# A change to a kernel

A Trainium2 kernel in raw Bass. Each change is traced through the code before it is run; then its result is given, and at the end why.

## The inputs

From the reference program:

~~~python
D_MODEL = 1024
BATCH = 1
SEQ = 256
DEPTH = 4
DEC_BATCH = 8
DEC_SEQ = 1
PAST_LEN = 2048
PAGE_SIZE = 128
N_MIXERS = 3
D_FF = 4 * D_MODEL
RMS_EPS = 1e-6
NEG_BIG = -1e30
GDN_HEADS = 8
GDN_DK = D_MODEL // GDN_HEADS
GDN_DV = D_MODEL // GDN_HEADS
GDN_KEY = GDN_HEADS * GDN_DK
GDN_VAL = GDN_HEADS * GDN_DV
GDN_CONV_CH = 2 * GDN_KEY + GDN_VAL
GDN_IN = GDN_CONV_CH + GDN_VAL + 2 * GDN_HEADS
CONV_W = 4
GDN_CHUNK = 64
ML_HEADS = 4
ML_DV = D_MODEL // ML_HEADS
ML_DK = ML_DV // 2
ML_IN = ML_HEADS * (2 * ML_DK + ML_DV) + D_MODEL + 2 * ML_HEADS
ML_CHUNK = 64
GATE_CAP = 15.0
RW_HEAD = 64
RW_HEADS = D_MODEL // RW_HEAD
RW_DECAY_LORA = 64
RW_A_LORA = 64
RW_GATE_LORA = 160
RW_GN_EPS = 64e-5
N_GDN_LAYERS = (DEPTH + 2) // 3
N_MLSTM_LAYERS = (DEPTH + 1) // 3
N_RWKV_LAYERS = DEPTH // 3
kernel_name = "hybrid_gdn_mlstm_rwkv7_decode_step"
~~~

The reference program's inputs, by name, type and shape:

~~~text
x_prompt: float32 [1, 256, 1024]
x_sample: float32 [8, 1, 1024]
state_gdn_conv: float32 [2, 8, 3, 3072]
state_gdn_S: float32 [2, 8, 8, 128, 128]
state_mlstm_C: float32 [1, 8, 4, 128, 256]
state_mlstm_n: float32 [1, 8, 4, 128]
state_mlstm_m: float32 [1, 8, 4]
state_rwkv_shift: float32 [1, 8, 1024]
state_rwkv_S: float32 [1, 8, 16, 64, 64]
norm_mix: float32 [4, 1024]
norm_ffn: float32 [4, 1024]
norm_final: float32 [1024]
gdn_w_in: float32 [2, 1024, 4112]
gdn_conv_w: float32 [2, 3072, 4]
gdn_a_log: float32 [2, 8]
gdn_dt_bias: float32 [2, 8]
gdn_norm_w: float32 [2, 128]
gdn_w_out: float32 [2, 1024, 1024]
ml_w_in: float32 [1, 1024, 3080]
ml_b_if: float32 [1, 8]
ml_norm_w: float32 [1, 1024]
ml_w_out: float32 [1, 1024, 1024]
rw_mu: float32 [1, 6, 1024]
rw_w_rkv: float32 [1, 3, 1024, 1024]
rw_w_o: float32 [1, 1024, 1024]
rw_w0: float32 [1, 1024]
rw_w1: float32 [1, 1024, 64]
rw_w2: float32 [1, 64, 1024]
rw_a0: float32 [1, 1024]
rw_a1: float32 [1, 1024, 64]
rw_a2: float32 [1, 64, 1024]
rw_g1: float32 [1, 1024, 160]
rw_g2: float32 [1, 160, 1024]
rw_k_k: float32 [1, 1024]
rw_k_a: float32 [1, 1024]
rw_r_k: float32 [1, 16, 64]
rw_lnx_w: float32 [1, 1024]
rw_lnx_b: float32 [1, 1024]
ffn_w1: float32 [4, 1024, 4096]
ffn_w2: float32 [4, 4096, 1024]
~~~

## The kernel

This version passes the check below. Parts that the changes do not touch are left out, as marked.

~~~python
import concourse.bass as bass
from concourse import mybir
from contextlib import ExitStack
import math
F32 = mybir.dt.float32
F32R = mybir.dt.float32r
ALU = mybir.AluOpType
ACT = mybir.ActivationFunctionType
AX = mybir.AxisListType
P = 128
D = 1024
KT = D // P
SEQ = 256
# ... lines 14 to 20 left out
RH = 16
# ... lines 22 to 27 left out
HD = 64
# ... lines 29 to 44 left out
    def seen(self, sem, n=1):
        self.waited[sem] = self.waited.get(sem, 0) + n
        return self.waited[sem]
    def up(self, sem, n=1):
        self.given[sem] = self.given.get(sem, 0) + n
        return n
    def own(self, sem):
        return self.given.get(sem, 0)
    def expect(self, sem, n=1):
        self.handed[sem] = self.handed.get(sem, 0) + n
        return self.handed[sem]
# ... lines 56 to 59 left out
def hybrid_trunk(nc, a, o):
    ctx = ExitStack()
    with ctx:
# ... lines 63 to 83 left out
        tri = sb("tri", [P, 6, 8, P])
# ... lines 85 to 107 left out
        halves = (slice(0, HD), slice(HD, P))
# ... lines 109 to 143 left out
        rt_ev = semaphore("rt_ev")
# ... lines 145 to 174 left out
        rk_ev = semaphore("rk_ev")
# ... lines 176 to 187 left out
        mrow_ok = semaphore("mrow_ok")
# ... lines 189 to 193 left out
        ar_ok = semaphore("ar_ok")
# ... lines 195 to 208 left out
        mvv_ev = semaphore("mvv_ev")
# ... lines 210 to 213 left out
        xj_ok = semaphore("xj_ok")
        conv_ev = cum_ev
        g_ok = ar_ok
# ... lines 217 to 222 left out
        mg_ok = ar_ok
# ... lines 224 to 226 left out
        mqk_ev = mvv_ev
# ... lines 228 to 273 left out
        mvv_mm = semaphore("mvv_mm")
# ... lines 275 to 290 left out
        mop_mm = mvv_mm
# ... lines 292 to 330 left out
        qs_ok = semaphore("qs_ok")
# ... lines 332 to 342 left out
        kT_mm = mvv_mm
# ... lines 344 to 352 left out
        ssq_ok = qs_ok
# ... lines 354 to 364 left out
        def A(i, n=1):
            return acts[:, 8 * i:8 * (i + n), :]
# ... lines 367 to 405 left out
        NP = RH // 2
        stf = st[:].rearrange("p a b -> p (a b)")
        rS = stf[:, 0:NP * NS * HD].rearrange("p (q s k) -> p q s k", q=NP, s=NS)
        xj = [A(7), A(3)]
# ... lines 410 to 412 left out
        EN = vkf.rearrange("p (q t) -> p q t", q=NP)
        rST = stf[:, 4 * D:8 * D].rearrange("p (q m n) -> p q m n", q=NP, m=4)
        lwt = trif[:, 4 * D:6 * D].rearrange("p (q c n) -> p q c n", q=NP, c=2)
        pend = cols[:].rearrange("p a b -> p (a b)")[:, 0:4 * NP].rearrange("p (q c) -> p q c", q=NP)
# ... lines 417 to 438 left out
        kd = rt(192).rearrange("p (i n) -> p i n", i=3)
        V4 = rt(256).rearrange("p (i q m b h) -> p i q m b h", i=2, q=NP, m=4, b=2)
        Wc = rt(64).rearrange("p (q m h) -> p q m h", q=NP, m=4)
# ... lines 442 to 445 left out
        CS = rt(512).rearrange("p (c q i h s) -> p c q i h s", c=2, q=NP, i=2, h=2)
        RTS = rt(128).rearrange("p (g n) -> p g n", g=2)
        selb = rt(NS)
        ws = rt(64)
# ... lines 450 to 455 left out
        SW_BANK, DOT_BANK, CT_BANKS, MVV_BANK = 4, 5, (6, 6), 7
# ... lines 457 to 467 left out
        MVM, krow_m, vrow_m = (nc.alloc_sbuf_tensor_at(n, [P, w], F32R, offset=place["tri"] + 4 * at)
                               for n, w, at in (("mvm", NS * 2 * P, 0), ("krow_m", P, 3520), ("vrow_m", 2 * P, 3648)))
# ... lines 470 to 539 left out
        def state_stores(i):
            return 16 * (0, GH, GH, GH + NP, 2 * GH + NP)[i + 1]
# ... lines 542 to 544 left out
        def _(sp):
# ... lines 546 to 548 left out
            for n, (copies, _) in enumerate(units):
                if n == last_back + RING:
                    for q in range(NP):
# ... lines 552 to 559 left out
                            sp.dma_start(o["gdn_S_s"][j, :, h].rearrange("s k v -> k s v"),
                                         st[:].rearrange("p (s h) d -> p h s d", h=GH)[:, h]).then_inc(ss_out, 16)
                if n >= RING:
                    used, value = units[n - RING][1]
                    sp.wait_ge(used, value)
                for copy in copies:
                    dst, src = copy(ring[:, n % RING])
                    sp.dma_start(dst, src).then_inc(w_in[n % RING], 16)
        @block.tensor
        def _(pe):
            count = Counts()
            last_read = {}
            def mm(out, lhsT, rhs, start=True, stop=True):
                return nc.tensor.matmul(out, lhsT, rhs, start=start, stop=stop)
            def tp(out, in_):
                n = in_.shape[0]
                return nc.tensor.transpose(out, in_, ident[0:n, 0:n])
            def norm(sq, summed=0):
                b = 7
                pe.wait_ge(*last_read[b])
                if summed:
                    pe.wait_ge(ssq_ok, count.seen(ssq_ok))
                    last = mm(ps[b][:, 0:T], ones[:], sq[:, 0, :], True, summed == KT)
                    count.seen(sq_ok, summed)
                for k in range(summed, KT):
                    pe.wait_ge(sq_ok, count.seen(sq_ok))
                    last = mm(ps[b][:, 0:T], ones[:], sq[:, k, :], k == 0, k == KT - 1)
                last.then_inc(ms_mm, count.up(ms_mm))
                last_read[b] = ms_ev, count.expect(ms_ev)
            def linear(src, n_cols, evac, ready, hooks=()):
                for u in range(n_cols // UNIT):
                    n = count.units
                    pe.wait_ge(w_in[n % RING], 16 * wloads[n])
                    for t in range(UT):
                        b = count.tiles % 8
                        pe.wait_ge(*last_read[b])
                        for k in range(KT):
                            if ready and u == 0 and t == 0:
                                pe.wait_ge(ready, count.seen(ready))
                            last = mm(ps[b][:, 0:T], ring[:, n % RING, k, t * P:(t + 1) * P], src(k), k == 0, k == KT - 1)
# ... lines 600 to 605 stand in the diff
            def split_linear(hi, lo, n_cols, evac, ready, kch=1, hooks=(), banks=8):
                for u in range(n_cols // UNIT):
                    for kc in range(kch):
                        for t in range(UT):
                            b = (count.tiles + t) % 8 if kch > 1 else count.tiles % banks
                            if kc == 0:
                                pe.wait_ge(*last_read[b])
                            pe.wait_ge(wlo_ok, count.parts + 1)
                            w_hi, w_lo = (parts[count.parts][3][:, count.parts % SPLITS, i] for i in range(2))
                            for k in range(KT):
                                if u == 0 and t == 0:
                                    pe.wait_ge(ready, count.seen(ready))
                                x_hi, x_lo = hi[:, kc * KT + k, :], lo[:, kc * KT + k, :]
                                mm(ps[b][:, 0:T], w_hi[:, k, :], x_hi, kc == 0 and k == 0, False)
                                mm(ps[b][:, 0:T], w_hi[:, k, :], x_lo, False, False)
                                last = mm(ps[b][:, 0:T], w_lo[:, k, :], x_hi, False, kc == kch - 1 and k == KT - 1)
                            if kc < kch - 1:
                                last.then_inc(w_part, count.up(w_part))
                            else:
                                last.then_inc(lin_rdy, count.up(lin_rdy))
                                done = evac(UT * u + t) if banks < 8 else evac
                                last_read[b] = done, count.expect(done)
                            count.parts += 1
                            if kch == 1:
                                count.tiles += 1
                            if t == 0 and u + 0.5 in hooks:
                                hooks[u + 0.5]()
                        count.units += 1
                    if kch > 1:
                        count.tiles += UT
                    if u in hooks:
                        hooks[u]()
            def invert64(fill, x_, m_, z_, px_):
                for l in range(LEVELS64):
                    for h in range(2):
                        pe.wait_ge(lm_ok, count.seen(lm_ok))
                        b = h
                        pe.wait_ge(*last_read[b])
                        if l:
                            pe.wait_ge(Q_ev, count.seen(Q_ev))
# ... lines 646 to 654 left out
                    for h in range(2):
# ... lines 656 to 659 left out
                        for m in range(8 * h, 8 * h + 8):
                            at = slice((m % 8) * HD, (m % 8 + 1) * HD)
# ... lines 662 to 672 left out
            def gdn(j):
# ... lines 674 to 732 left out
                def gram(c, b):
                    pe.wait_ge(*last_read[b])
                    tok = slice(c * HD, (c + 1) * HD)
# ... lines 736 to 767 left out
                split_linear(gdn_hi, mixer_lo, 4 * D, lambda n: taps_ok if n < 24 else gdn_ev, hnl_ok, banks=4,
                             hooks={3: log_decays_to_columns, 5: cumulate_decays, 11: sum_squares, 13: decay_exponents,
                                    14: query_exponents, 15: grams})
                def sample_products():
# ... lines 772 to 775 left out
                    for g in range(2):
                        cut = slice(g * P, (g + 1) * P)
                        for jj in range(4):
                            mm(ps[b][32 * jj:32 * jj + 32, cut], vv[:, 4 * g + jj, :], ident[:], True, False)
                        for s in range(NS):
                            for jj in range(4):
                                h = 4 * g + jj
                                mm(ps[b][32 * jj:32 * jj + 16, cut], statio[:, h, s, :], st[:, s * GH + h, :], False, s == NS - 1)
# ... lines 784 to 795 left out
                def token_major(c):
                    tok = slice(c * HD, (c + 1) * HD)
# ... lines 798 to 819 left out
                def outer_products(n):
                    h, _, *banks = OUTER[n]
                    g, r = h // 4, slice(32 * (h % 4), 32 * (h % 4) + 32)
# ... lines 823 to 868 left out
                def query_state(c):
                    b = 6 + c % 2
                    pe.wait_ge(*last_read[b])
                    tok = slice(c * HD, (c + 1) * HD)
                    for hh in range(4):
                        cut = slice(hh * P, (hh + 1) * P)
                        for g, r in enumerate(halves):
                            mm(ps[b][r, cut], QS[:, 4 * g + hh, tok], S6[c][:, 4 * g + hh, :], hh == 0, False)
                def scores(c):
# ... lines 878 to 880 left out
                    for hh in range(4):
                        cut = slice(hh * P, (hh + 1) * P)
                        for g, r in enumerate(halves):
                            last = mm(ps[b][r, cut], QK6[r, 4 * c + hh, :], VK[r, c, hh, :], c == 0, c == 0 or hh == 3)
# ... lines 885 to 913 left out
                for c in range(1, 4):
# ... lines 915 to 924 left out
                    if c == 1:
                        pe.wait_ge(qs_ok, count.seen(qs_ok, 4))
# ... lines 927 to 949 left out
                linear(lambda k: A(4)[:, k, :], D, x_upd, None)
            def mlstm(j):
# ... lines 952 to 1029 left out
                def outer_products(h, q, b):
# ... lines 1031 to 1033 left out
                    r = slice(32 * h, 32 * h + 32)
# ... lines 1035 to 1039 left out
                split_linear(mlstm_hi, mixer_lo, 3 * D, lambda n: ml_ev, hnl_ok, banks=4,
                             hooks={3: gates_to_columns, 5: cumulate_forget, 8.5: sample_gates, 8: sample_rows,
# ... lines 1042 to 1121 left out
                linear(lambda k: A(4)[:, k, :], D, x_upd, mo_ok)
            def rwkv(j):
# ... lines 1124 to 1144 left out
                for i in range(4):
                    if i == 2:
                        w = unit_in()
                    cut = (slice(0, 64), slice(64, 128), slice(0, 128), slice(128, 160))[i]
                    b = 3 + i
                    pe.wait_ge(*last_read[b])
                    for k in range(KT):
                        if i < 3:
                            pe.wait_ge(xj_ok, count.seen(xj_ok))
                        last = mm(ps[b][0:cut.stop - cut.start, 0:T], w[:, k, cut], xj[i % 2 if i < 3 else 0][:, k, :],
# ... lines 1155 to 1157 left out
                def back(parts, base, tiles=range(KT)):
                    for t in tiles:
# ... lines 1160 to 1166 left out
                        last_read[b] = rk_ev, count.expect(rk_ev)
# ... lines 1168 to 1171 left out
                def decays_to_rows():
                    pe.wait_ge(rk_ev, KT)
# ... lines 1174 to 1185 left out
                        pe.wait_ge(*last_read[b])
                        for m in range(4):
                            last = mm(ps[b][:, m * P:(m + 1) * P], lwt[:, 2 * q + m // 2, m % 2, :], up64[:])
                        last.then_inc(rcum_mm, count.up(rcum_mm))
                        last_read[b] = cum_ev, count.expect(cum_ev)
                def sum_key_squares(q0):
                    for q in range(q0, q0 + 4):
                        pe.wait_ge(kksq_ok, count.seen(kksq_ok))
                        b = KK_BANKS[q]
                        pe.wait_ge(*last_read[b])
                        mm(ps[b][:, 0:T], pair[:], hn[:, q, :]).then_inc(kk_mm, count.up(kk_mm))
                        last_read[b] = kk_act, count.expect(kk_act)
                def states_to_keys(q0):
                    if not q0:
                        pe.wait_ge(rS_in, count.seen(rS_in, 16 * NS))
                    for q in range(q0, q0 + 4):
                        b = RST_BANKS[q]
                        pe.wait_ge(*last_read[b])
                        for m in range(4):
                            last = tp(ps[b][:, m * P:(m + 1) * P], rS[:, q, 2 * m:2 * m + 2, :].rearrange("p s k -> p (s k)"))
                        last.then_inc(rt_mm, count.up(rt_mm))
                        last_read[b] = rt_ev, count.expect(rt_ev)
                def to_rows(c_):
                    b = CT_BANKS[c_]
                    pe.wait_ge(*last_read[b])
                    for g in range(2):
                        last = tp(ps[b][:, g * P:(g + 1) * P], CS[:, c_, 4 * g:4 * g + 4].rearrange("p q i h s -> p (q i h s)"))
                    last.then_inc(ct_mm, count.up(ct_mm))
                    last_read[b] = ct_ev, count.expect(ct_ev)
                def sample_vectors():
                    pe.wait_ge(kd_ok, count.seen(kd_ok))
                    b = SW_BANK
                    pe.wait_ge(*last_read[b])
                    mm(ps[b][:, 0:192], swapm, kd.rearrange("p i n -> p (i n)")).then_inc(sw_mm, count.up(sw_mm))
                    last_read[b] = sw_ev, count.expect(sw_ev)
                    pe.wait_ge(dp_ok, count.seen(dp_ok))
                    b = DOT_BANK
                    pe.wait_ge(*last_read[b])
                    mm(ps[b][:, 0:P], pair[:], dots[:, 0:2].rearrange("p i n -> p (i n)")).then_inc(
                        dot_mm, count.up(dot_mm))
# ... lines 1226 to 1247 stand in the diff
                pe.wait_ge(cs1_ok, count.seen(cs1_ok))
                to_rows(1)
                back([(P, 0, lo[2]), (32, D, lo[3])], w, range(4, KT))
                def gram(src, n, c, b):
                    pe.wait_ge(*last_read[b])
                    tok = slice(c * HD, (c + 1) * HD)
                    for qq in range(4):
                        q = 4 * n + qq
                        for r in halves:
                            out = ps[b][r, :].rearrange("p (a h i) -> p a h i", a=2, h=4)[:, :, qq, :]
                            last = mm(out, A(src)[r, q, tok], acts[r, q:q + 49:48, tok])
                    last.then_inc(rg_mm, count.up(rg_mm))
                    last_read[b] = rg_ev, count.expect(rg_ev)
                def token_major(src, n, cs, b):
                    pe.wait_ge(*last_read[b])
                    for i, c in enumerate(cs):
                        for qq in range(4):
                            for r in halves:
                                last = mm(ps[b][r, (4 * i + qq) * HD:(4 * i + qq + 1) * HD],
                                          A(src)[r, 4 * n + qq, c * HD:(c + 1) * HD], ids[r, :])
                    last.then_inc(rT_mm, count.up(rT_mm))
                    last_read[b] = rT_ev, count.expect(rT_ev)
                def sample_update(q):
                    b = 6 + q % 2
                    if q == 0:
                        pe.wait_ge(mvb_ok, count.seen(mvb_ok))
                        pe.wait_ge(ct_ev, count.seen(ct_ev, 2))
                    if q % 2 == 0:
                        pe.wait_ge(qs_ok, count.seen(qs_ok))
                    pe.wait_ge(*last_read[b])
                    r_ = slice(32 * (q % 4), 32 * (q % 4) + 32)
                    for m in range(4):
                        mm(ps[b][:, m * P:(m + 1) * P], rST[:, q, m, :], ident[:], m == 0, False)
                    mm(ps[b][:], RT[r_, 1, q // 4, :], MV[q // 4][r_].rearrange("p s k -> p (s k)"), False, True).then_inc(
                        rt_mm, count.up(rt_mm))
                    last_read[b] = su_ev, count.expect(su_ev)
                def bonus(q):
                    if q == 0:
                        pe.wait_ge(bon_ok, count.seen(bon_ok, NP))
                    b = 6 + q % 2
                    pe.wait_ge(*last_read[b])
                    mm(ps[b][:, 0:T], pair[:], hn[:, q, :]).then_inc(gn3_mm, count.up(gn3_mm))
                    last_read[b] = gn3_ev, count.expect(gn3_ev)
# ... lines 1291 to 1297 stand in the diff
                        sample_update(n)
                    elif n < 12:
                        gram(1, 0, n - 8, b)
                    elif n < 18:
                        token_major((2, 5, 1)[(n - 12) // 2], 0, (2 * (n % 2), 2 * (n % 2) + 1), b)
                    elif n < 22:
                        gram(5, 1, n - 18, b)
                    elif n < 28:
                        token_major((2, 5, 1)[(n - 22) // 2], 1, (2 * (n % 2), 2 * (n % 2) + 1), b)
                    else:
                        gram(1, 1, n - 28, b)
                invert64({at: lambda n=n: (first_fill(2 * n), first_fill(2 * n + 1)) for n, at in enumerate(PLACES)},
                         RX, RM, RZ[0], RPX)
                def new_sums(n, c, b):
                    pe.wait_ge(*last_read[b])
                    for qq in range(4):
                        at = slice(qq * HD, (qq + 1) * HD)
                        for r in halves:
                            last = mm(ps[b][r, at], RKAK[n][r, 1, 4 * c + qq, :], RV[n][r, c, qq, :], True, c == 0)
                        if c:
                            for r in halves:
                                last = mm(ps[b][r, at], A(6)[r, 4 * n + qq, c * HD:(c + 1) * HD], RS[c % 2][r, qq, :], False, True)
                    last.then_inc(h_mm, count.up(h_mm))
                    last_read[b] = h_ev, count.expect(h_ev)
                def solved(n, c, b):
                    pe.wait_ge(h_ev, count.seen(h_ev))
                    pe.wait_ge(*last_read[b])
                    for qq in range(4):
                        for r in halves:
                            last = mm(ps[b][r, qq * HD:(qq + 1) * HD], RZ[n][r, 4 * c + qq, :], rbuf[r, qq, :])
                    last.then_inc(h_mm, count.up(h_mm))
                    last_read[b] = h_ev, count.expect(h_ev)
                def new_state(n, c, b):
                    pe.wait_ge(h_ev, count.seen(h_ev))
                    pe.wait_ge(*last_read[b])
                    for qq in range(4):
                        at = slice(qq * HD, (qq + 1) * HD)
                        for r in halves:
                            mm(ps[b][r, at], RB[n][r, c, qq, :], ubuf[r, qq, :], True, False)
                        for r in halves:
                            last = mm(ps[b][r, at], RK[n][r, c, qq, :], RV[n][r, c, qq, :], False, True)
                    last.then_inc(g_mm, count.up(g_mm))
                    last_read[b] = s0_ok, count.expect(s0_ok)
                def outputs(n, c, b):
                    pe.wait_ge(*last_read[b])
                    for qq in range(4):
                        at = slice(qq * HD, (qq + 1) * HD)
# ... lines 1345 to 1404 left out
                for q in range(4, NP + 1):
                    if q < NP:
# ... lines 1407 to 1411 left out
                linear(lambda k: A(4)[:, k, :], D, x_upd, go_ok)
# ... lines 1413 to 1426 left out
            for i in range(DEPTH):
                norm(squares if i else A(7), KT - 2)
                (gdn, mlstm, rwkv)[i % 3](i // 3)
                split_linear(hn_split[:, 0], hn_split[:, 1], FF, relu_ev, hnl_ok, hooks={1: lambda: norm(A(7), KT)})
# ... lines 1431 to 1443 left out
        def _(ac):
# ... lines 1445 to 1511 left out
            def gdn(j):
# ... lines 1513 to 1522 left out
                gates = (slice(0, GH), slice(32, 32 + GH))
# ... lines 1524 to 1639 left out
            def mlstm(j):
# ... lines 1641 to 1656 left out
                for n in range(24):
# ... lines 1658 to 1662 left out
                    if n == 14:
                        ac.wait_ge(mrow_ok, count.seen(mrow_ok))
# ... lines 1665 to 1695 left out
                def scaled_rows(h):
                    two = slice(2 * h, 2 * h + 2)
# ... lines 1698 to 1719 left out
            def rwkv(j):
# ... lines 1721 to 1728 left out
                def tile(dst, n, f=ACT.Copy, bias=None):
                    count.tiles += 1
                    ac.wait_ge(lin_rdy, count.tiles)
                    act(A(dst)[:, n, :], ps[(count.tiles - 1) % 8][:, 0:T], f,
                        bias=0.0 if bias is None else vec2[:, bias + n:bias + n + 1]).then_inc(rk_ev, count.up(rk_ev))
# ... lines 1734 to 1738 left out
                def key_squares(q0):
                    for q in range(q0, q0 + 4):
                        ac.wait_ge(kkr_ok, count.seen(kkr_ok))
                        act(hn[:, q, :], A(6)[:, q, :], ACT.Square).then_inc(kksq_ok, count.up(kksq_ok))
                def key_norms(q0):
                    for q in range(q0, q0 + 4):
# ... lines 1745 to 1749 left out
                def states_to_keys(q0):
                    for q in range(q0, q0 + 4):
                        ac.wait_ge(rt_mm, count.seen(rt_mm))
                        act(rST[:, q], ps[RST_BANKS[q]][:].rearrange("p (m n) -> p m n", m=4), ACT.Copy).then_inc(
                            rt_ev, count.up(rt_ev))
                for n in range(KT):
# ... lines 1756 to 1761 left out
                    elif n == 5:
                        for q in range(4):
                            ac.wait_ge(rcum_mm, count.seen(rcum_mm))
                            v = ps[CUM_BANKS[q]][:].rearrange("p (a t) -> p a t", a=2)
                            act(EN[:, 2 * q:2 * q + 2], v, ACT.Exp, scale=W_SCALE)
                            act(A(4)[:, 2 * q:2 * q + 2, 0:SEQ], v, ACT.Exp, scale=-W_SCALE).then_inc(cum_ev, count.up(cum_ev))
                        act(ws.rearrange("p (q s) -> p q s", q=NP), A(4)[:, :, SEQ:T], ACT.Exp, scale=-W_SCALE).then_inc(
# ... lines 1769 to 1859 left out
                for q in range(4, NP + 1):
                    if q < NP:
# ... lines 1862 to 1891 left out
        def _(dv):
# ... lines 1893 to 1901 left out
            def copy(out, in_):
                return nc.vector.tensor_copy(out, in_)
# ... lines 1904 to 1968 left out
            def invert64(fill, x_, m_, z_):
                for l in range(LEVELS64):
# ... lines 1971 to 1973 left out
                    for h in range(2):
                        eight = slice(8 * h, 8 * h + 8)
# ... lines 1976 to 1990 left out
            def gdn(j):
                def conv_states():
                    for h in range(2):
                        dv.wait_ge(conv_T, count.seen(conv_T))
                        copy(swin[:, 12 * h:12 * h + 12, :, 0:3],
# ... lines 1996 to 2009 left out
                ga, gb = slice(0, GH), slice(32, 32 + GH)
# ... lines 2011 to 2023 left out
                def sample_conv(a0, a1):
                    copy(swin[:, a0:a1, :, 3], tail[:, a0:a1, 3:]).then_inc(dv_step, count.up(dv_step))
# ... lines 2026 to 2031 left out
                for n in range(24):
# ... lines 2033 to 2043 left out
                    if n == 7:
                        dv.wait_ge(gT_mm, count.seen(gT_mm))
                        copy(gcol[:, :, GH:2 * GH], ps[4][:, 0:16].rearrange("p (a n) -> p a n", a=2)).then_inc(gT_ev, count.up(gT_ev))
                    if n == 11:
                        dv.wait_ge(gc_mm, count.seen(gc_mm))
                        copy(RG[0:2 * GH, 0:SEQ], ps[5][0:2 * GH, 0:SEQ]).then_inc(dv_step, count.up(dv_step))
# ... lines 2050 to 2070 left out
                qs_, ks_, vs_ = (acts[:, 8 * i:8 * i + 8, SEQ:T] for i in range(3))
# ... lines 2072 to 2078 left out
                tt(hs8(qk_s), qs_, hs8(E6[:, 1]), ALU.mult)
                if not j:
                    copy(sel4[:].rearrange("p (h a n) -> p h a n", h=4, a=4), four_times(ident[:]))
# ... lines 2082 to 2103 left out
                def high_low(dst, src, low):
                    step(copy(dst[:], src))
                    return stt(dst[:], dst[:], low, ALU.mult, src, ALU.subtract)
                def sample_outputs():
# ... lines 2108 to 2110 left out
                    for g in range(2):
                        copy(A(4)[:, 4 * g:4 * g + 4, SEQ:T],
# ... lines 2113 to 2146 left out
                def gate_columns(c_):
                    dv.wait_ge(oc_mm, count.seen(oc_mm))
                    tok = slice(c_ * HD, (c_ + 1) * HD)
# ... lines 2150 to 2155 left out
                copy(S6[1][:, 0:4, :], mats(4))
                copy(S6[1][:, 4:8, :], mats(5)).then_inc(s_ok, count.up(s_ok))
# ... lines 2158 to 2181 left out
            def mlstm(j):
# ... lines 2183 to 2188 left out
                copy(msm[:, 11], ps[2][:, 0:MH * NS]).then_inc(nT_ev, count.up(nT_ev))
# ... lines 2190 to 2201 left out
                s = slice(SEQ, T)
# ... lines 2203 to 2214 left out
                copy(cols[:, 0, :], ps[5][:, 0:16]).then_inc(mT_ev, count.up(mT_ev))
# ... lines 2216 to 2227 left out
                while d < SEQ:
                    copy(b_[:, 0:d], a_[:, 0:d])
# ... lines 2230 to 2240 left out
                ts(r[2][:, 0:1], r[4][:, SEQ - 1:SEQ], -1.0, ALU.mult).then_inc(mrow_ok, count.up(mrow_ok))
# ... lines 2242 to 2251 left out
                def sample_operands():
                    dv.wait_ge(mb_mm, count.seen(mb_mm))
                    copy(msm[:, 0:3].rearrange("p k (h s) -> p k h s", h=MH),
                         ps[4][:, 0:96].rearrange("p (h k s) -> p k h s", h=MH, k=3))
                    copy(emc, ps[4][:, 96:104].rearrange("p (c h) -> p c h", c=2)).then_inc(mb_ev, count.up(mb_ev))
                    copy(statq.rearrange("p h s n -> p h (s n)")[:, :, 0:7 * 33 + 1:33], q_)
                    copy(khm, bc(k_, 4, 2))
# ... lines 2259 to 2268 left out
                def high_low(dst, src, low):
                    step(copy(dst[:], src))
# ... lines 2271 to 2335 left out
                def norm_of(h):
                    two = slice(2 * h, 2 * h + 2)
# ... lines 2338 to 2377 left out
            def rwkv(j):
# ... lines 2379 to 2387 left out
                for n, m in enumerate((1, 4, 5, 2, 0, 3)):
                    if n in (2, 3, 4):
                        dv.wait_ge(lo_mm, (1, 2, 4)[n - 2])
                    elif n == 5:
                        stt(cent[:], pair[:], -1.0 / HD, ALU.mult, ident[:], ALU.add)
                        for h in range(2):
                            copy(swapm[:, h * HD:(h + 1) * HD], ident[:, (1 - h) * HD:(2 - h) * HD])
# ... lines 2395 to 2398 left out
                    for k in range(KT):
                        mu = vec1[:, V_MU + KT * m + k:V_MU + KT * m + k + 1]
                        stt(xj[n % 2][:, k, :], xx[:, k, :], mu, ALU.mult, hn[:, k, :], ALU.add).then_inc(
                            xj_ok, count.up(xj_ok))
                dv.wait_ge(xj_ok, count.own(xj_ok))
                dv.wait_ge(rk_ev, 3 * KT)
                for q in range(NP):
# ... lines 2406 to 2410 left out
                def cap(q0):
                    for q in range(q0, q0 + 4):
                        dv.wait_ge(kk_mm, count.seen(kk_mm))
                        ts(hn[:, q, :], ps[KK_BANKS[q]][:, 0:T], 1e-24, ALU.max).then_inc(kk_act, count.up(kk_act))
                def keys(q0):
                    four = range(q0, q0 + 4)
                    for q in four:
                        dv.wait_ge(kkn_rs, count.seen(kkn_rs))
                        last = tt(A(6)[:, q, :], A(6)[:, q, :], hn[:, q, :], ALU.mult)
                    step(last)
                    for q in four:
                        last = ts(hn[:, q, :], A(5)[:, q, :], 1.0, ALU.subtract, vec2[:, V_KA + q:V_KA + q + 1], ALU.mult)
                    step(last)
                    for q in four:
                        stt(A(1)[:, q, :], hn[:, q, :], 1.0, ALU.add, A(1)[:, q, :], ALU.mult)
                    for q in four:
                        last = tt(A(5)[:, q, :], A(5)[:, q, :], A(6)[:, q, :], ALU.mult)
                    step(last)
                def bonus_products(q0):
                    dv.wait_ge(rk_ev, 3 * KT + q0 + 4)
                    for q in range(q0, q0 + 4):
                        last = stt(hn[:, q, :], A(0)[:, q, :], vec2[:, V_RK + q:V_RK + q + 1], ALU.mult, A(1)[:, q, :], ALU.mult)
                        last.then_inc(bon_ok, count.up(bon_ok))
                    dv.wait_ge(bon_ok, count.own(bon_ok))
                def decayed(q0):
                    qs_ = slice(q0, q0 + 4)
                    def later(i, cut):
                        return A(i)[:, qs_, 0:SEQ].rearrange("p q (c t) -> p q c t", c=4)[:, :, :, cut]
                    tt(later(6, slice(1, HD)), later(6, slice(1, HD)), later(4, slice(0, HD - 1)), ALU.mult)
                    tt(A(0)[:, qs_, 0:SEQ], A(0)[:, qs_, 0:SEQ], A(4)[:, qs_, 0:SEQ], ALU.mult)
                    tt(A(1)[:, qs_, 0:SEQ], A(1)[:, qs_, 0:SEQ], EN[:, qs_, :], ALU.mult)
                    tt(A(5)[:, qs_, 0:SEQ], A(5)[:, qs_, 0:SEQ], EN[:, qs_, :], ALU.mult).then_inc(ar_ok, count.up(ar_ok))
                cap(0)
                keys(0)
                cap(4)
                keys(4)
                bonus_products(0)
                dv.wait_ge(ws_ok, count.seen(ws_ok))
                copy(pend, A(4)[:, :, 0:SEQ].rearrange("p q (c t) -> p q c t", c=4)[:, :, :, HD - 1])
                decayed(0)
                bonus_products(4)
                def smp(i):
# ... lines 2453 to 2459 stand in the diff
                tt(qs(dots[:, 1]), smp(1), smp(0), ALU.mult).then_inc(dp_ok, count.up(dp_ok))
                for h in range(2):
                    half = slice(h * HD, (h + 1) * HD)
                    copy(CS[half, 0, :, 0, h], smp(5)[half])
                    last = copy(CS[half, 0, :, 1, h], smp(1)[half])
                last.then_inc(cs_ok, count.up(cs_ok))
                dv.wait_ge(kd_ok, count.own(kd_ok))
                dv.wait_ge(sw_mm, count.seen(sw_mm))
                for b2 in range(2):
                    half = slice(b2 * HD, (b2 + 1) * HD)
                    for h in range(2):
                        src = kd[half] if h == b2 else ps[SW_BANK][half, 0:192].rearrange("p (i n) -> p i n", i=3)
                        v = src.rearrange("p i (q m b) -> p i q m b", q=NP, m=4)[:, :, :, :, b2]
                        copy(Wc[half, :, :, h], v[:, 2])
                        last = copy(V4[half, :, :, :, b2, h], v[:, 0:2])
                last.then_inc(sw_ev, count.up(sw_ev))
                dv.wait_ge(dot_mm, count.seen(dot_mm))
                copy(dots[:, 2:4], ps[DOT_BANK][:, 0:P].rearrange("p (i n) -> p i n", i=2)).then_inc(dot_ev, count.up(dot_ev))
                dv.wait_ge(ct_ev, count.seen(ct_ev))
                step(tt(RTS, RT[:, 0, :, 0:HD], RT[:, 0, :, HD:], ALU.add))
# ... lines 2480 to 2485 stand in the diff
                for h in range(2):
                    half = slice(h * HD, (h + 1) * HD)
                    first = ts(sa[half, 0].rearrange("p (n b) -> p n b", b=2), v[half, :, 0, :, h], -1.0, ALU.mult)
                    if not h:
                        first.then_inc(mrow_ok, count.up(mrow_ok))
                    last = copy(sa[half, 1].rearrange("p (n b) -> p n b", b=2), v[half, :, 1, :, h])
                last.then_inc(mvv_ev, count.up(mvv_ev))
                dv.wait_ge(mvv_ev, count.own(mvv_ev))
                dv.wait_ge(rk_ev, 5 * KT)
                for h in range(2):
                    half = slice(h * HD, (h + 1) * HD)
                    copy(CS[half, 1, :, 0, h], qs(sa[half, 0]))
                    last = copy(CS[half, 1, :, 1, h], smp(2)[half])
                last.then_inc(cs1_ok, count.up(cs1_ok))
                dv.wait_ge(dot_ev, count.own(dot_ev))
                tt(dots[:, 2], dots[:, 2], sa[:, 0], ALU.mult)
                step(tt(qs(dots[:, 3]), qs(dots[:, 3]), smp(2), ALU.mult))
                step(tt(dots[:, 2], dots[:, 2], dots[:, 3], ALU.add))
                step(tt(smp(4), qs(dots[:, 2]), qs(sa[:, 1]), ALU.add))
                def gram(dst, c_, b):
                    dv.wait_ge(rg_mm, count.seen(rg_mm))
                    tt(dst[:, :, 4 * c_:4 * c_ + 4, :], ps[b][:].rearrange("p (a n t) -> p a n t", a=2, n=4),
                       bc(su64[:], 4, 2), ALU.mult).then_inc(rg_ev, count.up(rg_ev))
                for c_ in range(4):
                    gram(RBAB[0], c_, c_)
                def first_fill(n):
                    b = 6 + n % 2
                    if 8 <= n < 12:
                        gram(RKAK[0], n - 8, b)
                    elif 18 <= n < 22:
                        gram(RBAB[1], n - 18, b)
                    elif 28 <= n < 32:
                        if n == 28:
                            dv.wait_ge(ss_out, state_stores(2))
                        gram(RKAK[1], n - 28, b)
                invert64({at: lambda n=n: (first_fill(2 * n), first_fill(2 * n + 1)) for n, at in enumerate(PLACES)},
                         RX, RM, RZ[0])
                def bonus(q):
                    dv.wait_ge(gn3_mm, count.seen(gn3_mm))
                    tt(hn[:, q, :], ps[6 + q % 2][:, 0:T], A(2)[:, q, :], ALU.mult).then_inc(gn3_ev, count.up(gn3_ev))
# ... lines 2526 to 2552 left out
                for q in range(4, NP):
# ... lines 2554 to 2556 left out
            for k in range(KT):
                dv.wait_ge(x_T, count.seen(x_T))
                copy(x[:, k, :], ps[k][:, 0:T]).then_inc(x_upd, count.up(x_upd))
# ... lines 2560 to 2570 left out
            copy(vec1[:], ps[0][:, 0:P])
            copy(vec2[:], ps[0][:, P:P + 58]).then_inc(vec_ok, count.up(vec_ok))
# ... lines 2573 to 2579 left out
        def _(po):
# ... lines 2581 to 2596 left out
            def masks():
# ... lines 2598 to 2622 left out
                for g, r in enumerate(halves):
                    at = slice(g * HD, (g + 1) * HD)
# ... lines 2625 to 2649 left out
            def gdn(j):
# ... lines 2651 to 2662 left out
                for l in range(LEVELS64):
                    for h in range(2):
                        eight = slice(8 * h, 8 * h + 8)
# ... lines 2666 to 2673 left out
                    if 1 <= l < 5:
# ... lines 2675 to 2678 left out
                        gp_.tensor_tensor(part, part, A(0)[:, 2 * l - 2:2 * l, 0:SEQ], ALU.mult).then_inc(qs_ok, count.up(qs_ok))
# ... lines 2680 to 2716 left out
                    po.wait_ge(x_upd, 16 * i)
                load(wba[:], a["gdn_w_in"][j][:, 4 * D:].rearrange("(k p) n -> p k n", p=P), wba_in)
                load(gp[:, 0:1], a["gdn_a_log"][j].rearrange("(h a) -> h a", a=1), gp_in)
                load(gp[:, 1:2], a["gdn_dt_bias"][j].rearrange("(h a) -> h a", a=1), gp_in)
                load(cw[:], a["gdn_conv_w"][j].rearrange("(n p) t -> p n t", p=P), cw_in)
                if i:
                    sum_squares(squares, KT - 2)
                    po.wait_ge(x_upd, 16 * i + KT)
                    po.wait_ge(ss_out, state_stores(i - 1))
                load(rowbuf(4, 24, 3 * D), a["state_gdn_conv"][j].rearrange("b t c -> (b t) c"), crow_in)
                if i:
                    load(st[:], a["state_gdn_S"][j].rearrange("s h k v -> k (s h) v"), st_in)
            def mlstm(j):
                po.wait_ge(mrow_ok, count.seen(mrow_ok))
                load(o["m_p"][0, 0].rearrange("(h a) -> h a", a=1), rows[0:MH, 2, 0:1], ml_out)
                for s in range(NS):
                    load(o["m_s"][0, s].rearrange("(h a) -> h a", a=1), rows[0:MH, 2, SEQ + s:SEQ + s + 1], ml_out)
                for h in range(MH):
                    po.wait_ge(mop_ev, count.seen(mop_ev, 4))
                    load(o["C_s"][0, :, h].rearrange("s k v -> k s v"), stc[:, h], sts_out)
                po.wait_ge(mn_ev, count.seen(mn_ev))
                for h in range(MH):
                    load(o["n_s"][0, :, h, :], nout[h * NS:(h + 1) * NS, :], ml_out)
                load(o["n_p"][0, 0], nout[32:36, :], ml_out)
                load(o["C_p"][0, 0].rearrange("h k v -> k h v"), ml_read[:, :, 0:2 * P], ml_out)
            def load_mlstm(i):
                po.wait_ge(x_upd, 16 * i)
                load(wba[:, :, 0:2 * MH], a["ml_w_in"][0][:, 3 * D:].rearrange("(k p) n -> p k n", p=P), wba_in)
                for n in range(2):
                    load(gp[0:MH, n:n + 1], a["ml_b_if"][0, n * MH:(n + 1) * MH].rearrange("(h a) -> h a", a=1), gp_in)
                for s in range(NS):
                    load(m0row[:, s:s + 1], a["state_mlstm_m"][0, s].rearrange("(h a) -> h a", a=1), m0_in)
                sum_squares(squares, KT - 2)
                po.wait_ge(x_upd, 16 * i + KT)
                for h in range(MH):
                    load(nrow[h * NS:(h + 1) * NS, :], a["state_mlstm_n"][0, :, h, :], nrow_in)
                po.wait_ge(ss_out, state_stores(0))
                load(st[:].rearrange("p (n r) v -> p n (r v)", r=2), a["state_mlstm_C"][0].rearrange("s h k v -> k (s h) v"), st_in)
            def rwkv(j):
                po.wait_ge(sh_ev, count.seen(sh_ev, 2))
# ... lines 2757 to 2771 stand in the diff
                    gp_.tensor_tensor(part, part, bc(flat_w[:, 16 * n:16 * n + 16], HD, 2), ALU.mult).then_inc(
                        qs_ok, count.up(qs_ok))
                for n in range(2):
                    for l in range(LEVELS64):
                        for h in range(2):
                            eight = slice(8 * h, 8 * h + 8)
                            if l or n:
                                po.wait_ge(P_mm, count.seen(P_mm))
                            if not l and not h:
                                po.wait_ge(rg_ev, count.seen(rg_ev, 8 if n else 4))
                            if l == 1:
                                po.wait_ge(Q_ev, count.seen(Q_ev))
                            gp_.tensor_tensor(RM[:, eight, :], RBAB[n][:, 1, eight, :], bc(lvl64[:, l, :], 8, 1), ALU.mult).then_inc(
                                lm_ok, count.up(lm_ok))
                    count.seen(Q_ev, 2 * LEVELS64 - 2)
                count.seen(P_mm, 2)
                count.seen(rg_ev, 4)
                for n in range(2):
                    po.wait_ge(s2T_ev, count.seen(s2T_ev, 1 if n else NP + 1))
                    load(o["rS_p"][0, 0, 8 * n:8 * n + 8].rearrange("(q h) v k -> (h v) q k", h=2), s2o, rp_out)
            def load_rwkv(i):
                sum_squares(squares, KT - 2)
                po.wait_ge(x_upd, 16 * i + KT)
                load(shin, a["state_rwkv_shift"][0], shin_in)
                po.wait_ge(sts_out, 16 * MH)
                for s in range(NS):
                    load(rS[:, :, s, :], a["state_rwkv_S"][0, s].rearrange("(q h) v k -> (h v) q k", h=2), rS_in)
            count.seen(sq_ok, KT)
            for i in range(DEPTH):
                (load_gdn, load_mlstm, load_rwkv)[i % 3](i)
                if i == 0:
                    masks()
                (gdn, mlstm, rwkv)[i % 3](i // 3)
                sum_squares(A(7), KT)
            sum_squares(squares, KT - 2)
            for t in range(3):
                n = P if t < 2 else NS
                po.wait_ge(y_ev, count.seen(y_ev, 2))
                dst = o["y_p"][0, t * P:(t + 1) * P, :] if t < 2 else o["y_s"][:, 0, :]
                load(dst, rowbuf(1 + t, n, D), y_out)
# ... lines 2812 to 2845 left out
~~~

## The check

Each version is built for the chip and then run in the instruction-level simulator with its race detector on. The run must end, and the outputs must be finite and agree with the reference within bounds. A version can fail by a data race, a semaphore race, a deadlock, NaN or inf, wrong values, a read of memory that it has not written, or a refusal by the build. The simulator fills memory that was never written with NaN and refuses most reads of bytes that still belong to an earlier tile. The race detector takes semaphore waits and drains, with what follows from them, as order. Queue order serves between TensorE's matmuls and transposes, except in the row-tile case below; on another engine it does not order a compute instruction's write after an earlier compute instruction's read, whatever the distance. It also counts as data races, when nothing orders them, two engines on one PSUM bank and 32-partition quadrant, reads included; two matmuls from different row tiles of one tiling mode into one bank and quadrant; and two Pool instructions in which different Q7 cores both read or both write the same 16 partitions, the cores being counted from each operand's start partition. A wait on an engine's compute instruction covers its earlier compute instructions. Most reads of SBUF or PSUM bytes last written under another tensor's name are refused, padding included.

## Change 1, to the kernel above

~~~diff
--- before.py
+++ after.py
@@ -600,6 +600,8 @@
                         last.then_inc(lin_rdy, count.up(lin_rdy))
                         count.tiles += 1
                         last_read[b] = evac, count.expect(evac)
+                        if t == 0 and u + 0.5 in hooks:
+                            hooks[u + 0.5]()
                     count.units += 1
                     if u in hooks:
                         hooks[u]()
@@ -1226,22 +1228,25 @@
                     last_read[b] = dot_ev, count.expect(dot_ev)
                     pe.wait_ge(cs_ok, count.seen(cs_ok))
                     to_rows(0)
-                def sample_reads():
-                    pe.wait_ge(*last_read[SW_BANK])
-                    pe.wait_ge(rt_ev, count.seen(rt_ev, NP))
+                def sample_reads(q0):
                     b = MVV_BANK
-                    pe.wait_ge(*last_read[b])
-                    for q in range(NP):
+                    if not q0:
+                        pe.wait_ge(*last_read[SW_BANK])
+                        pe.wait_ge(rt_ev, count.seen(rt_ev, NP))
+                        pe.wait_ge(*last_read[b])
+                    for q in (q0, q0 + 1):
                         for m in range(4):
                             at = (q * 4 + m) * 8
                             last = mm(ps[b][:, at:at + 8], rST[:, q, m, :], V4[:, :, q, m])
-                    last.then_inc(mvv_mm, count.up(mvv_mm))
-                    last_read[b] = mvv_ev, count.expect(mvv_ev)
+                    if q0 == NP - 2:
+                        last.then_inc(mvv_mm, count.up(mvv_mm))
+                        last_read[b] = mvv_ev, count.expect(mvv_ev)
                 linear(lambda k: xj[1][:, k, :], D, rk_ev, xj_ok, hooks={1: decays_to_rows, 2: cumulate_decays})
                 linear(lambda k: xj[0][:, k, :], D, rk_ev, xj_ok,
                        hooks={0: lambda: sum_key_squares(0), 1: lambda: sum_key_squares(4),
                               2: lambda: states_to_keys(0), 3: lambda: states_to_keys(4)})
-                linear(lambda k: xj[1][:, k, :], D, rk_ev, xj_ok, hooks={0: sample_vectors, 1: sample_reads})
+                linear(lambda k: xj[1][:, k, :], D, rk_ev, xj_ok, hooks={0: sample_vectors, 1.5: lambda: sample_reads(0), 1: lambda: sample_reads(2),
+                                                                     2.5: lambda: sample_reads(4), 2: lambda: sample_reads(6)})
                 pe.wait_ge(lo_ev, count.seen(lo_ev, 2))
                 w = unit_in().rearrange("p k n -> p (k n)")
                 back([(P, 0, lo[2]), (32, D, lo[3])], w, range(4))
@@ -1291,7 +1296,7 @@
                 pe.wait_ge(ar_ok, count.seen(ar_ok))
                 for c_ in range(4):
                     gram(5, 0, c_, c_)
-                pe.wait_ge(qs_ok, count.seen(qs_ok))
+                pe.wait_ge(ar_ok, count.seen(ar_ok))
                 def first_fill(n):
                     b = 6 + n % 2
                     if n < 8:
@@ -2453,7 +2458,7 @@
                     return A(i)[:, :, SEQ:T]
                 def qs(ap):
                     return ap.rearrange("p (q s) -> p q s", q=NP)
-                copy(qs(kd[:, 2]), qs(ws)).then_inc(mrow_ok, count.up(mrow_ok))
+                copy(qs(kd[:, 2]), qs(ws))
                 copy(qs(kd[:, 0]), smp(6))
                 tt(qs(kd[:, 1]), qs(ws), smp(0), ALU.mult).then_inc(kd_ok, count.up(kd_ok))
                 tt(qs(dots[:, 0]), smp(5), smp(0), ALU.mult)
@@ -2480,6 +2485,7 @@
                 for g in range(2):
                     last = tt(MV[g], bc(RTS[:, g], NS, 1), bc(selb, HD, 2), ALU.mult)
                 last.then_inc(mvb_ok, count.up(mvb_ok))
+                decayed(4)
                 dv.wait_ge(sw_ev, count.own(sw_ev))
                 dv.wait_ge(mvv_mm, count.seen(mvv_mm))
                 v = ps[MVV_BANK][:, 0:256].rearrange("p (n i b h) -> p n i b h", i=2, b=2, h=2)
@@ -2757,15 +2763,6 @@
                 load(o["shift_p"][0], shrow[0:1, :], sh_out)
                 load(o["shift_s"][0], shrow[1:, :], sh_out)
                 po.wait_ge(mrow_ok, count.seen(mrow_ok))
-                qs_ = slice(4, 8)
-                def later(i, cut):
-                    return A(i)[:, qs_, 0:SEQ].rearrange("p q (c t) -> p q c t", c=4)[:, :, :, cut]
-                gp_.tensor_tensor(A(5)[:, qs_, 0:SEQ], A(5)[:, qs_, 0:SEQ], EN[:, qs_, :], ALU.mult)
-                gp_.tensor_tensor(A(1)[:, qs_, 0:SEQ], A(1)[:, qs_, 0:SEQ], EN[:, qs_, :], ALU.mult)
-                gp_.tensor_tensor(A(0)[:, qs_, 0:SEQ], A(0)[:, qs_, 0:SEQ], A(4)[:, qs_, 0:SEQ], ALU.mult)
-                gp_.tensor_tensor(later(6, slice(1, HD)), later(6, slice(1, HD)), later(4, slice(0, HD - 1)), ALU.mult).then_inc(
-                    qs_ok, count.up(qs_ok))
-                po.wait_ge(mrow_ok, count.seen(mrow_ok))
                 flat_w = Wc.rearrange("p q m h -> p (q m h)")
                 for n in range(4):
                     part = rST[:, 2 * n:2 * n + 2].rearrange("p q m (h v) -> p (q m h) v", h=2)
~~~

### Trace

1. The diff, in order.
   - `linear`: a hook call after tile `t == 0`, keyed `u + 0.5`.
   - `sample_reads` becomes `sample_reads(q0)`, two `q` per call, called at hooks 1.5, 1, 2.5 and 2 of the third linear. It touches bank 7, `sw_ev`, `rt_ev`, `mvv_mm` and `mvv_ev`.
   - PE's second wait before `first_fill` moves from `qs_ok` to `ar_ok`.
   - DVE: `copy(qs(kd[:, 2]), qs(ws))` loses its `mrow_ok` increment.
   - DVE: `decayed(4)` is added after `mvb_ok`; it touches A(0), A(1), A(5), A(6), A(4) and EN for q 4..7, and increments `ar_ok`.
   - Pool: the same four products go, with one `mrow_ok` wait and one `qs_ok` increment.

2. Hook order. The keys 0 to 3 over D = 1024 columns give four units of two tiles. The order in the third linear is tile 0, tile 1, `sample_vectors`, tile 2, reads(0), tile 3, reads(2), tile 4, reads(4), tile 5, reads(6), tile 6, tile 7. Calls with the default `hooks=()` give false for `u + 0.5 in hooks`; the other printed `linear` hooks have integer keys only. All eight `q` are covered once: 0-1, 2-3, 4-5, 6-7.

3. Does a linear tile now land in bank 7 while the reads are half done? `b = count.tiles % 8`. Printed column counts are 4D, 3D, FF and D, that is 32, 24, 32 and 8 tiles, and the k and r linears before are 8 each, so the v linear starts at a multiple of 8 as far as printed. Tiles 3, 4 and 5 use banks 3, 4 and 5. Tile 7 uses bank 7, after reads(6) has set `last_read[b] = mvv_ev, count.expect(mvv_ev)`. The bank's earlier reader is waited for at `q0 == 0`, and nothing printed puts another user in it before reads(6). Closed.

4. Does splitting disturb accumulation? Each `mm(ps[b][:, at:at + 8], ...)` uses the default start and stop, with `at = (q*4+m)*8`: 0..56 for reads(0), 192..248 for reads(6). The Trainium skill's PSUM page says that a first matmul clears the bank's written bits and not its data. Nothing here adds onto an earlier result, so the finished columns remain.

5. Are V4 and rST ready at the earlier point? Reads(0) waits `last_read[SW_BANK]`, which `sample_vectors` set to `sw_ev` for bank 4; tile 4 replaces it only later. DVE puts `sw_ev` on the last V4 copy. `rt_ev` is seen NP = 8 times at once, so rST of all eight `q` is there for the later calls. The one increment `if q0 == NP - 2` follows all 32 matmuls of the same queue, and matmuls complete in program order, so DVE's `mvv_mm` wait covers every column.

6. Can the waits, now before tile 3 instead of after it, deadlock? `sw_ev` needs DVE to pass `sw_mm`, which PE issued in hook 0; DVE's earlier waits there, `kk_mm`, `kkn_rs`, `rk_ev` up to 32 (r done) and `ws_ok` among them, do not come from the v linear.

7. `rt_ev` comes from ACT's `states_to_keys`, whose place among the v tiles is left out. Could it stand after v tile 3's evacuation? The transposes for q 4..7 are issued after r's tile 7. If they use four banks, at least two are among 0, 1, 2, 4, 5 and 6, and PE waits for all of those banks in tiles 0 to 2 and in `sample_vectors`, before reads(0). ACT evacuates the four in one loop that waits only on `rt_mm`, already issued. So ACT must reach that loop before tile 3 in the passing order too. `RST_BANKS` itself is unseen; with distinct banks the question closes.

8. `mrow_ok` counts. In mlstm DVE gives one and Pool sees one. In rwkv DVE now gives one, on `first` (the sa product), and Pool sees one: total 2, wait for 2. That increment follows DVE's waits on `sw_ev` and `mvv_mm`. Pool's rST product therefore starts after PE read rST and after Wc was written, as required of the wait that remains. The kd copy loses nothing else: `kd_ok` on a later DVE instruction covers it.

9. `qs_ok` counts. Pool gave 1 + 4 in rwkv, and PE saw 1 + 4 (`q % 2 == 0` in `sample_update`, four times). Now it is 4 and 4. The first `sample_update` meets the n = 0 product, which multiplies q 0 and 1: the right pair. The later norm's number drops by one, with the increments and PE's running count still matching.

10. `ar_ok` counts. DVE gives two in rwkv through `count.up`, and PE sees two. Both increments are on the DVE queue with waits on own completions between them, so the first PE wait cannot be met by the second out of turn. The aliases `g_ok` and `mg_ok` carry on from PE's and DVE's running counts. Whether another engine counts this semaphore in the last gdn layer is in omitted lines.

11. Are `decayed(4)`'s inputs final? A(0) was evacuated by ACT before `rk_ev` 32, waited for in `bonus_products(4)`. A(1), A(5) and A(6) end in `keys(4)`, whose last products pass `step(last)`. A(4) and EN come from ACT before `ws_ok`, which DVE waited for.

12. Does DVE write after an unordered own read? On DVE queue order alone does not count. A(0) and A(1) were last read in `bonus_products(4)`, closed by `dv.wait_ge(bon_ok, count.own(bon_ok))`. A(6) was last read by the A(5) product, followed by `step`. The `smp` reads use SEQ:T while the products write 0:SEQ. `pend` only reads A(4). Inside `decayed(4)` the four outputs are different tiles, each in place on itself.

13. Does another engine touch q 4..7 early? The four grams between the two PE waits use `gram(5, 0, c_, c_)`, so q = 0..3 only. n = 1 fills come after the second `ar_ok` wait. That increment sits on the A(5) product, the last of four, and covers the others. Later DVE writes over any reused space follow `dv.wait_ge(mvv_ev, count.own(mvv_ev))`, which covers `decayed(4)`.

14. Legality. The new DVE call has the shape of `decayed(0)`, float32 SBUF operands all starting at partition 0; VectorE's cross-quadrant hazard cannot arise. `decayed` is defined earlier in the same function. Pool's remaining lines use none of the removed names `qs_` or `later` in what is printed. No space is added.

15. Weighing. Bank 7, the three counters and the operand order hold on the printed lines. The riskiest new access is `decayed(4)` rewriting A(0), A(1), A(5) and A(6) on DVE, closed by the `bon_ok` wait and `keys`' steps before it and PE's second `ar_ok` wait after it. What remains open is ACT's unseen order for `rt_ev` and unseen waiters on `ar_ok` and `qs_ok`. The forecast is a pass.

Verdict before the run: it passes the check (chance of passing: 84 in 100).

### Result

The version passed the check. It also gave the right result on a Trainium2 chip.

## Why change 1 passed

A near version failed with a data race:

~~~text
RaceCondition: Single-core race (core 0)
READ(tri) without proper synchronization with prior op WRITE(tri) which is DVE instruction #900, but this READ is only synchronized with DVE instructions through #898.
Prior Instruction I-20074 : DVE TensorCopy out=[dt.float32@tri_set+1216:[[6144, 64], [4, 64]]] in=[dt.float32@tri_set+1024:[[6144, 64], [2, 64]]] 
Current Instruction I-7457 :  PE Matmult out=[dt.float32@ps7_set+64:[[512, 128], [1, 8]]] in=[dt.float32@tri_set+1248:[[6144, 128], [128, 2], [1, 4]], dt.float32@st_set+5120:[[8192, 128], [1, 128]]] start_tensor_calc=True stop_tensor_calc=True tile_size=(128, 128) tile_position=(0, 0) 
~~~

From that version to this one:

~~~diff
--- before.py
+++ after.py
@@ -1246,6 +1246,6 @@
                        hooks={0: lambda: sum_key_squares(0), 1: lambda: sum_key_squares(4),
                               2: lambda: states_to_keys(0), 3: lambda: states_to_keys(4)})
-                linear(lambda k: xj[1][:, k, :], D, rk_ev, xj_ok, hooks={0: sample_vectors, 1: lambda: sample_reads(0), 1.5: lambda: sample_reads(2),
-                                                                     2: lambda: sample_reads(4), 2.5: lambda: sample_reads(6)})
+                linear(lambda k: xj[1][:, k, :], D, rk_ev, xj_ok, hooks={0: sample_vectors, 1.5: lambda: sample_reads(0), 1: lambda: sample_reads(2),
+                                                                     2.5: lambda: sample_reads(4), 2: lambda: sample_reads(6)})
                 pe.wait_ge(lo_ev, count.seen(lo_ev, 2))
                 w = unit_in().rearrange("p k n -> p (k n)")
~~~

The place that could most easily have broken is the order of the four `sample_reads` calls, since only the call with `q0 == 0` carries the waits. `hooks[u + 0.5]()` runs after `t == 0`, before `hooks[u]`, so `1.5: lambda: sample_reads(0), 1: lambda: sample_reads(2)` runs q0 = 0, 2, 4, 6. PE therefore passes `pe.wait_ge(*last_read[SW_BANK])`, which is `sw_ev`, before any V4 read.

The near version gave key 1 to `sample_reads(0)` and key 1.5 to `sample_reads(2)`, so q = 2 ran first, with no wait.

Its message fits. The matmul writes ps7 at 64 = (2·4+0)·8. It reads rST at 5120 = 4096+2·512 and V4 at 1248 = 1216+2·16. The unsynchronised write is the V4 copy from kd with h == b2 == 0. "Only through #898" is likely the copy that raises `cs_ok`, which PE awaited for `to_rows(0)`; the `Wc` and V4 copies follow it.

The swap also put `sample_reads(6)`, which raises `mvv_mm`, before `sample_reads(4)`; no message shows that second fault (not run).

The deciding rule comes from the check and the message: a PE read needs a semaphore path from the DVE write. The hook order comes from the code.

The trace in hindsight. The forecast was right. Step 2 decided it by running the fractional keys in order. Step 5 named the `sw_ev` and `rt_ev` waits in `sample_reads(0)` and the final `mvv_mm` increment after 32 matmuls (8·4). Step 15 ranked `decayed(4)` as the riskiest access, while the near run shows the call order to be the fragile place; steps 2 and 5 had closed it.

Step 2's four units of two tiles rest on unprinted `UNIT` and `UT`. Step 7 rests on unseen `RST_BANKS` and ACT order. Step 10 leaves other `ar_ok` users open. For the simulator's run the result settles those doubts. The correct chip output was observed separately.

To carry over. When one routine is split into calls hung on loop hooks and only the first call waits while only the last signals, run the hook order by hand, fractional keys included, and check that the waiting call runs first and the signalling call last.
